# A change to a kernel

A Trainium2 kernel in raw Bass. Each change is traced through the code before it is run; then its result is given, and at the end why.

## The inputs

From the reference program:

~~~python
D_MODEL = 1024
BATCH = 1
SEQ = 256
DEPTH = 2
MIX_WIDTH = D_MODEL
POOL_WIDTH = MIX_WIDTH // 2
POOL_WINDOWS = (2, 4, 8, 16)
POOL_GROUPS = len(POOL_WINDOWS)
POOL_GC = POOL_WIDTH // POOL_GROUPS
N_HEADS = 4
QK_NOPE = 128
QK_ROPE = 64
V_HEAD = 128
QK_HEAD = QK_NOPE + QK_ROPE
MLA_WIDTH = N_HEADS * V_HEAD
Q_LORA = 384
KV_LORA = 256
ROPE_THETA = 10000.0
SOFTMAX_SCALE = 1.0 / math.sqrt(QK_HEAD)
Q_BLOCK = 128
IN_COLS = POOL_WIDTH + Q_LORA + KV_LORA + QK_ROPE
D_FF = 2816
N_SUBLAYERS = 3
EPS = 1e-6
DEPTH_2 = 1
D_MIX = D_MODEL
D_SSM = D_MIX // 2
D_ATTN = D_MIX - D_SSM
SSM_GROUP = 16
N_SSM_GROUPS = D_SSM // SSM_GROUP
SSM_STATE = 64
DT_MIN = 1e-3
DT_MAX = 1e-1
HEAD_DIM = 64
N_HEADS_2 = D_ATTN // HEAD_DIM
MOBA_BLOCK = 256
MOBA_TOPK = 3
Q_CHUNK = 16
D_FF_2 = -(-8 * D_MODEL // (3 * 256)) * 256
RMS_EPS = 1e-6
_first_inputs = second_inputs
_narrow_inputs = second_inputs
_drawn_inputs = setup_inputs
def setup_inputs(seed=0):
    out = dict(first_inputs(seed))
    for name, value in second_inputs(seed + 1).items():
        if name != "x":
            out[name + "_2"] = value
    return out
def setup_inputs(seed=0):
    import zlib
    import numpy as np
    out = dict(_drawn_inputs(seed))
    spreads = {}
    factors = {'q_a_norm': 3.371, 'ssm_a_re_2': 2.887}
    for name, (base, spread) in spreads.items():
        noise = np.random.default_rng([zlib.crc32(name.encode()), seed]).standard_normal(out[name].shape)
        drawn = base * np.exp(spread * noise) if base else spread * noise
        out[name] = __import__('jax').numpy.asarray(drawn.astype(out[name].dtype))
    for name, factor in factors.items():
        out[name] = (out[name] * factor).astype(out[name].dtype)
    return out
~~~

## The kernel

This version passes the check below. Parts that the changes do not touch are left out, as marked.

~~~python
import math
from contextlib import ExitStack
import numpy as np
import concourse.bass as bass
from concourse import mybir
F32 = mybir.dt.float32
F32R = mybir.dt.float32r
I32 = mybir.dt.int32
ALU = mybir.AluOpType
ACT = mybir.ActivationFunctionType
AX = mybir.AxisListType
P = 128
D = 1024
S = 256
TT = S // P
KC = D // P
FF = 2816
FB = FF // P
DEPTH = 2
# ... lines 20 to 23 left out
QCH, KVCH = 3, 2
# ... lines 25 to 40 left out
C_FREQ, C_SIGN, C_ARE, C_AIM, C_DT, C_ID = 0, 1, 2, 18, 34, 50
C_FOLD = C_ID + P
C_RATIO = C_FOLD + P
C_MASK = C_RATIO + 4 * PADT
C_BRE = C_MASK + 384
# ... lines 46 to 57 stand in the diff
        if n == parts - 1:
            out.append(float(np.float32(rest)))
        else:
            scale = 2.0 ** (bits - 1 - math.floor(math.log2(rest)))
            out.append(math.floor(rest * scale) / scale)
        rest -= out[-1]
    return out
class Steps:
    def __init__(self, engine, sem):
        self.engine, self.sem, self.n = engine, sem, 0
    def did(self, instruction):
        instruction.then_inc(self.sem, 1)
        self.n += 1
    def settle(self):
        self.engine.wait_ge(self.sem, self.n)
    def then(self, instruction):
        self.did(instruction)
        self.settle()
def program(nc, x_in, positions, consts, cols, rows, ada, ffn_gu, ffn_dn, mix_w, mix2_w, out):
    ctx = ExitStack()
    with ctx:
        def sem(name):
            return ctx.enter_context(nc.semaphore(name))
        def bank(name):
            return ctx.enter_context(nc.psum_tensor(name, [P, 512], F32))
# ... lines 83 to 88 left out
        hT = sb(ctx, "hT", [P, KC, S])
# ... lines 90 to 98 left out
        gate_b = sb(ctx, "gate_b", [P, D])
        cst = sb(ctx, "cst", [P, C_N])
        lc = sb(ctx, "lc", [P, L_N])
# ... lines 102 to 105 left out
        mod_raw = sb(ctx, "mod_raw", [P, 3 * DEPTH, 3 * KC])
        mods = sb(ctx, "mods", [P, 16])
        gg = sb(ctx, "gg", [P, KC])
        gs = sb(ctx, "gs", [P, KC])
# ... lines 110 to 113 left out
        mag = sb(ctx, "mag", [P, ST])
        cos1 = sb(ctx, "cos1", [P, ST])
        sin1 = sb(ctx, "sin1", [P, ST])
        cre = sb(ctx, "cre", [P, ST])
        cim = sb(ctx, "cim", [P, ST])
# ... lines 119 to 124 stand in the diff
        area = ExitStack()
        stage = sb(area, "stage", [P, STAGES, D])
        area.close()
        ecos = sb(ctx, "ecos", [P, ST, S])
        esin = sb(ctx, "esin", [P, ST, S])
        bbd = sb(ctx, "bbd", [P, 2, UT, 4, 2, 16])
        area = ExitStack()
        c_row = sb(area, "c_row", [P, D])
        area.close()
        row_b = sb(ctx, "row_b", [P, D])
# ... lines 135 to 141 left out
        pro = sb(work, "pro", [P, STAGES, D])
# ... lines 143 to 206 left out
        sig = hT[:, 0:UT, :]
        rmax2 = sb(work, "rmax2", [P, HEADS2, 2])
        negm2 = sb(work, "negm2", [P, HEADS2, 2])
        psum2, prec2 = (sp[:, r, :].rearrange("p (t h) -> p t h", t=2) for r in (5, 6))
        work.close()
        pos_i = hT[:, 3, :].bitcast(I32)
        gu_bank = [bank("gu_bank0"), bank("gu_bank1")]
        yb = [bank(f"y_bank{n}") for n in range(4)]
        tb = [bank("t_bank0"), bank("t_bank1")]
        zb = [*gu_bank, *tb]
        x_loaded, cst_loaded, masks_loaded, pos_loaded, lc_loaded, c_loaded = (
# ... lines 218 to 224 stand in the diff
        wg_loaded, rows_loaded, stored = sem("wg_loaded"), [sem("row_loaded0"), sem("row_loaded1")], sem("stored")
        dve_step, act_step, pool_step = sem("dve_step"), sem("act_step"), sem("pool_step")
        ones_set, c_ready, bbd_done = sem("ones_set"), sem("c_ready"), sem("bbd_done")
        prep_act, prep_args, prep_dve = sem("prep_act"), sem("prep_args"), sem("prep_dve")
        mod_done, gg_done = sem("mod_done"), sem("gg_done")
        x_ready, sq_done, part_done, ss_ps, rms_ready, t_ready = sem("x_ready"), sem("sq_done"), sem("part_done"), sem("ss_ps"), sem("rms_ready"), sem("t_ready")
        fsq_done, fpart_done, fss_ps, fms_ready, frms_ready, xf_ready, xf_ps, x_tok_copied = (
            sem("fsq_done"), sem("fpart_done"), sem("fss_ps"), sem("fms_ready"), sem("frms_ready"), sem("xf_ready"), sem("xf_ps"), sem("x_tok_copied"))
        x_tok_ready, tok_rooted, xn_ready, tr_ready, hT_ready = sem("x_tok_ready"), sem("tok_rooted"), sem("xn_ready"), sem("tr_ready"), sem("hT_ready")
        hT_hi_done, hT_lo_done = sem("hT_hi_done"), sem("hT_lo_done")
        gu_hi_done, gu_lo_done, dn_hi_done, dn_lo_done = sem("gu_hi_done"), sem("gu_lo_done"), sem("dn_hi_done"), sem("dn_lo_done")
        gu1_hi_half = sem("gu1_hi_half")
        gu_ps, silu_done, prod_done, act_hi_done, act_done, dn_used, y_ps = (
            sem("gu_ps"), sem("silu_done"), sem("prod_done"), sem("act_hi_done"), sem("act_done"), sem("dn_used"), sem("y_ps"))
        tile_ps, tile_out, wout_done, mix_done = sem("tile_ps"), sem("tile_out"), sem("wout_done"), sem("mix_done")
        w_hi_done, w_lo_done = sem("w_hi_done"), sem("w_lo_done")
        sq_ready, lat_ss, lat_rooted, lat_done = sem("sq_ready"), sem("lat_ss"), sem("lat_rooted"), sem("lat_done")
        kr_turned, kr_ps, kr_ready, qr_ready, diff_ready = sem("kr_turned"), sem("kr_ps"), sem("kr_ready"), sem("qr_ready"), sem("diff_ready")
        sc_ps, sm_done, negm_ready, p_ready, pn_ready = sem("sc_ps"), sem("sm_done"), sem("negm_ready"), sem("p_ready"), sem("pn_ready")
        tables_done, bb_ps, bb_done, bu_ps, bu_used, scanned, turned, states_done, c_ps, skip_done, v_used = (
            sem("tables_done"), sem("bb_ps"), sem("bb_done"), sem("bu_ps"), sem("bu_used"), sem("scanned"), sem("turned"), sem("states_done"),
            sem("c_ps"), sem("skip_done"), sem("v_used"))
        gelu_done, glu_ps, sig_done, glu_done, sq2_done, ssm_ss, ssm_rooted, mix2_done = (
            sem("gelu_done"), sem("glu_ps"), sem("sig_done"), sem("glu_done"), sem("sq2_done"), sem("ssm_ss"), sem("ssm_rooted"), sem("mix2_done"))
        sc2_ps, sm2_done, negm2_done, p2_done, pt_ps, pt_out, o_ps, o_done, o_rooted, on_done, ot_ps, kz_zero = (
            sem("sc2_ps"), sem("sm2_done"), sem("negm2_done"), sem("p2_done"), sem("pt_ps"), sem("pt_out"), sem("o_ps"), sem("o_done"),
            sem("o_rooted"), sem("on_done"), sem("ot_ps"), sem("kz_zero"))
        post_sq, post_rooted = sem("post_sq"), sem("post_rooted")
        block = ctx.enter_context(nc.Block())
        def half(b):
            return slice(512 * b, 512 * (b + 1))
        def tok(t):
            return slice(P * t, P * (t + 1))
# ... lines 258 to 264 stand in the diff
            for kind, k in MOD_ORDER:
                if q < MOD_COLS[kind]:
# ... lines 267 to 273 stand in the diff
        def split_used(l, m):
            if m < SPLITS - KC:
                q = ZT + 8
                return tile_ps, TILES * l + [*range(1, ZT + 1), ZT + 3, ZT + 6, q, q + HEADS, q + HEADS + POOLG + TT][m]
            return wout_done, (KC - 1) * l + m - (SPLITS - KC) + 1
        def split_used2(m):
            if m < 12:
                return tile_ps, TILES * DEPTH + m + 1
            if m < 15:
                return v_used, m - 11
            if m == 15:
                return tile_ps, TILES * DEPTH + 14
            return wout_done, (KC - 1) * DEPTH + m - 15
# ... lines 287 to 306 left out
        def _(sp_):
            def load_gu(g, b):
                sp_.dma_start(raw_gu[:, b, :], ffn_gu[g]).then_inc(gu_loaded[b], 16)
            def load_dn(g, b):
                sp_.dma_start(raw_dn[:, b, :], ffn_dn[g]).then_inc(dn_loaded[b], 16)
            def next_block(base, n, b):
                sp_.wait_ge(gu_lo_done, base + n + 1)
                load_gu(base + n + 2, b)
                sp_.wait_ge(dn_lo_done, base + n + 1)
# ... lines 316 to 322 left out
            def units(src, at, which, used):
                for n in which:
                    if n >= RING:
                        sp_.wait_ge(*used(n - RING))
                    sp_.dma_start(ring[:, n % RING, :], src[at + n])\
# ... lines 328 to 330 left out
                    if n == POOL_UNIT:
                        return tile_ps, TILES * l + ZT + 8 + HEADS + POOLG
                    return w_lo_done, SPLITS * l + n - (n > POOL_UNIT) + 1
                return used
            def mixer2_used(n):
# ... lines 336 to 357 stand in the diff
                first_blocks(2 * FB * l)
# ... lines 359 to 365 stand in the diff
            units(mix2_w, 0, range(RING, 19), mixer2_used)
            sp_.wait_ge(sc2_ps, HEADS2)
            for n in range(2):
                sp_.dma_start(wg[:, 2 * n:2 * n + 2, :], mix2_w[UNITS2 + n].rearrange("p (c n) -> p c n", c=2)).then_inc(wg_loaded, 16)
            units(mix2_w, 0, range(19, UNITS2), mixer2_used)
            sp_.wait_ge(o_ps, HEADS2)
            for n, to in enumerate((row_b, gate_b)):
                sp_.dma_start(to[:, :], rows[n + 1:n + 2].to_broadcast([P, D])).then_inc(rows_loaded[n], 16)
            ffn_loads(4 * FB)
            for t in range(TT):
                for b in range(2):
                    sp_.wait_ge(x_tok_ready, 2 * TT + 2 * t + b + 1)
                    sp_.dma_start(out.rearrange("(t p) d -> p t d", p=P)[:, t, half(b)], x_tok[:, t, half(b)]).then_inc(stored, 16)
            sp_.wait_ge(stored, 16 * 2 * TT)
        @block.gpsimd
        def _(pool):
            step = Steps(pool, pool_step)
            pool.memset(ones[:, :], 1.0).then_inc(ones_set, 1)
# ... lines 384 to 390 stand in the diff
            pool.wait_ge(prep_dve, 1)
            pool.wait_ge(masks_loaded, 16)
            step.did(pool.memset(bbd[:, :, :, :, :, :], 0.0))
            step.then(pool.memset(cz[:, :, :, :, :], 0.0))
            bre, bim = (cst[:, c:c + 256].rearrange("p (s h) -> p s h", h=16) for c in (C_BRE, C_BIM))
            c_re, c_im = (cst[:, c:c + 256].rearrange("p (s h) -> p s h", h=16) for c in (C_CRE, C_CIM))
# ... lines 397 to 399 left out
            for r, (fr, fi, op) in enumerate(((bre, bim, ALU.subtract), (bim, bre, ALU.add))):
# ... lines 401 to 406 left out
            for n, (src, sign) in enumerate(((c_re, 1.0), (c_im, -1.0))):
                for g in range(2):
                    rows_ = slice(64 * g, 64 * g + 64)
                    step.then(pool.tensor_scalar(cz[rows_, n, :, g, :], src[rows_], sign, None, ALU.mult))
# ... lines 411 to 413 left out
            pool.wait_ge(tile_ps, TILES * DEPTH + 3)
# ... lines 415 to 418 left out
            for s in range(ST):
# ... lines 420 to 426 left out
                pool.tensor_tensor(mc[:, s % 2, 0, :], mc[:, s % 2, 0, :], ms[:, s % 2, 1, :], ALU.subtract).then_inc(states_done, 1)
                pool.tensor_tensor(mc[:, s % 2, 1, :], mc[:, s % 2, 1, :], ms[:, s % 2, 0, :], ALU.add).then_inc(states_done, 1)
        @block.tensor
        def _(pe):
            def sums(kt):
# ... lines 432 to 440 stand in the diff
            def sums_weighted():
                pe.wait_ge(fpart_done, 1)
                for c in (0, 4, 5, 6, 7):
                    if c:
                        pe.wait_ge(fsq_done, c + 1)
                    last = pe.matmul(gu_bank[1][:, 0:S], ones[:, :], hT[:, c, :], start=c == 0, stop=c == KC - 1)
                last.then_inc(fss_ps, 1)
            def clear(bank_):
                pe.matmul(bank_[:, :], zero[:, 0:1].to_broadcast([P, P]), zero[:, 0:1].to_broadcast([P, 512]), start=True, stop=False)
            def transposes():
                for t in range(TT):
                    for c in range(KC):
                        if c % 4 == 0:
                            pe.wait_ge(xn_ready, 2 * t + c // 4 + 1)
                        last = pe.transpose(yb[c // 2][:, S * (c % 2) + P * t:S * (c % 2) + P * (t + 1)], xn[:, t, tok(c)], ident)
# ... lines 456 to 468 left out
            def by_chunk(kt, targets):
                for c in range(KC):
                    pe.wait_ge(hT_hi_done, KC * kt + c + 1)
                    if c < KC - 1:
# ... lines 473 to 476 left out
                        pe.wait_ge(hT_lo_done, KC * kt + c + 1)
                        for to, w, _, _, _ in targets:
                            pe.matmul(to, w(c)[0], hT_lo[:, c, :], start=False, stop=False)
                    else:
                        pe.wait_ge(hT_lo_done, KC * kt + c + 1)
# ... lines 482 to 485 left out
            def ffn(f, pair):
# ... lines 487 to 541 left out
                kt = 3 * (f // 2) + 2 * (f % 2)
# ... lines 543 to 567 left out
            def mixer(l):
# ... lines 569 to 613 left out
                for g, sums in enumerate((sumA[:, 0], sumB[:, 0], sumA[:, 2], sumB[:, 2])):
                    to = tile_bank()
                    pe.matmul(to[:, 0:S], ring[:, POOL_UNIT % RING, tok(g)], sums[:, PADT:PADT + S], start=True, stop=True).then_inc(tile_ps, 1)
# ... lines 617 to 656 left out
                def head_out(h, turned_at):
# ... lines 658 to 660 left out
                    pe.matmul(to[:, P:S], v[:, 1, tok(h)], pT[:, h, S:S + P], start=False, stop=True).then_inc(tile_ps, 1)
# ... lines 662 to 675 left out
                w_last = mix_chunk(KC - 1)
                for dc in range(KC):
                    if dc >= 3:
                        last = w_out_part(KC - 2, w, dc)
                        if dc == KC - 1:
# ... lines 681 to 693 stand in the diff
                    clear(bank_)
                ffn(2 * l + 1, True)
                sums(3 * l + 3)
                if l < DEPTH - 1:
                    pe.wait_ge(prod_done, FB * (2 * l + 2))
                    pe.wait_ge(rms_ready, 3 * l + 4)
                    for bank_ in gu_bank:
                        clear(bank_)
            sums_weighted()
            base = TILES * DEPTH
            pe.wait_ge(bbd_done, 1)
            pe.wait_ge(x_ready, KC * NORMS)
            for r in range(2):
                for u in range(UT):
                    last = pe.transpose(yb[2 + r][:, tok(u)], bbd[:, r, u, :, :, :].rearrange("p j g h -> p (j g h)"), ident)
                last.then_inc(bb_ps, 1)
            def col_tile(n):
# ... lines 711 to 714 left out
                product(zb[n % 4][:, 0:S], split_unit(DEPTH, n)).then_inc(tile_ps, 1)
# ... lines 716 to 851 left out
        def _(act):
# ... lines 853 to 856 left out
            def squares(kt):
                for c in range(KC):
                    if kt:
                        act.wait_ge(x_ready, KC * (kt - 1) + c + 1)
                    else:
                        act.wait_ge(x_loaded, 16)
                    act.activation(sq_x[:, c, :], x[:, c, :], ACT.Square).then_inc(sq_done, 1)
                    if kt == NORMS:
                        act.activation(hT[:, c, :], x[:, c, :], ACT.Square, scale=lc[:, B_FIN + c:B_FIN + c + 1]).then_inc(fsq_done, 1)
            def root(kt):
                act.wait_ge(ss_ps, kt + 1)
                act.activation(rmsT[:, :], ss_bank(kt), ACT.Sqrt, bias=eps, scale=1.0 / D).then_inc(rms_ready, 1)
            def shifted(kt):
                act.wait_ge(mod_done, kt + 1)
                for c in range(KC):
                    act.wait_ge(t_ready, KC * kt + c + 1)
                    act.activation(hT_hi[:, c, :], hT[:, c, :], ACT.Identity, bias=mods[:, KC + c:KC + c + 1]).then_inc(hT_hi_done, 1)
            def tok_norm():
                for t in range(TT):
# ... lines 876 to 881 left out
                    act.activation(rms[:, t:t + 1], b, ACT.Sqrt, bias=a, scale=1.0 / D).then_inc(tok_rooted, 1)
            def tok_scaled(gain):
                def hi(n):
                    act.activation(hT_hi[:, ht_step(n), :], hT[:, ht_step(n), :], ACT.Copy).then_inc(hT_hi_done, 1)
# ... lines 886 to 909 left out
            def split_block0(f):
                act.wait_ge(gu_loaded[0], 8 * FB * f + 16)
                act.activation(gu_hi[:, 0, :, :, :].rearrange("p h c n -> p (h c n)"), raw_gu[:, 0, :], ACT.Copy).then_inc(gu_hi_done, 1)
# ... lines 913 to 916 left out
            def ffn(f, before_last=None):
# ... lines 918 to 928 left out
                def silu(n):
# ... lines 930 to 933 left out
                    act.activation(sg[:, b, :], gu_bank[b][:, 0:S], ACT.Silu).then_inc(silu_done, 1)
# ... lines 935 to 947 left out
            def mixer(l):
# ... lines 949 to 988 left out
                for g in range(POOLG):
                    mixed(g, scale=lc[:, L_PSC + g:L_PSC + g + 1])
# ... lines 991 to 1004 left out
                    if h == 2:
                        split(l, SPLITS - KC + SLOTS + 3)
                    mixed(POOLG + h - 1)
                mixed(POOLG + HEADS - 1)
# ... lines 1009 to 1016 stand in the diff
            act.wait_ge(prep_args, 1)
            act.activation(mag[:, :], sp[:, 1, :], ACT.Exp).then_inc(prep_act, 1)
            for to, arg in ((sin1, sp[:, 3, :]), (cos1, sp[:, 4, :]), (sinT, hT[:, 0, :]), (cosT, hT[:, 1, :])):
# ... lines 1020 to 1029 stand in the diff
                split(l, 0)
                split(l, 1)
                act.wait_ge(dn_used, (FB - 1) * 2 * l + FB - 2)
                split(l, 2)
                table(ACT.Sqrt)
                squares(3 * l + 1)
                root(3 * l + 1)
                shifted(3 * l + 1)
                mixer(l)
                split_block0(2 * l + 1)
                split_block1(2 * l + 1)
                squares(3 * l + 2)
                root(3 * l + 2)
                shifted(3 * l + 2)
                if l < DEPTH - 1:
                    ffn(2 * l + 1, lambda: split_block0(2 * l + 2))
                    split_block1(2 * l + 2)
                else:
# ... lines 1048 to 1052 left out
                    act.wait_ge(lc_loaded, 16 * DEPTH + 16)
# ... lines 1054 to 1059 left out
            act.activation(ma[:, 1, :], ma[:, 0, :], ACT.Sqrt, bias=eps, scale=1.0 / D).then_inc(frms_ready, 1)
            for c in range(KC):
                act.wait_ge(t_ready, KC * NORMS + c + 1)
                act.activation(hT_hi[:, c, :], hT[:, c, :], ACT.Copy).then_inc(hT_hi_done, 1)
# ... lines 1064 to 1123 left out
            for e in range(UT):
                act.wait_ge(glu_ps, e + 1)
                act.activation(sig[:, e, :], yb[e][:, 0:S], ACT.Sigmoid, bias=lc[:, B_GLU + e:B_GLU + e + 1]).then_inc(sig_done, 1)
# ... lines 1127 to 1136 left out
            def post_norm(n, banks):
                for t in range(TT):
# ... lines 1139 to 1147 left out
                    act.activation(rms[:, t:t + 1], b, ACT.Sqrt, bias=a, scale=1.0 / D).then_inc(post_rooted, 1)
# ... lines 1149 to 1157 left out
        def _(dve):
            step = Steps(dve, dve_step)
            summing = Steps(dve, mod_step)
            def turn_into(r, r_cos, angle, tmp):
                pi = 3.1415925
                step.then(dve.tensor_scalar(tmp, angle, 1 / TWO_PI, ROUND, ALU.mult, ALU.add))
                step.then(dve.tensor_scalar(tmp, tmp, -ROUND, None, ALU.add))
                for n, piece in enumerate(split_two_pi(4, 9)):
                    step.then(dve.scalar_tensor_tensor(r, tmp, -piece, r if n else angle, ALU.mult, ALU.add))
                step.then(dve.tensor_scalar(r, r, pi, -pi, ALU.min, ALU.max))
                step.then(dve.tensor_scalar(tmp, r, math.pi / 2, -TWO_PI, ALU.is_gt, ALU.mult))
                step.then(dve.scalar_tensor_tensor(r_cos, r, math.pi / 2, tmp, ALU.add, ALU.add))
                return dve.tensor_scalar(r_cos, r_cos, pi, -pi, ALU.min, ALU.max)
            def column(q):
                kind, k, at = piece_of(q)
                if q < PRO:
                    dve.wait_ge(pro_loaded[q], 16)
                else:
                    dve.wait_ge(ada_loaded[q % STAGES], 16 * ((q - PRO) // STAGES + 1))
                to = at + (MOD_COLS["m"] if kind == "g" else 0)
                summing.did(dve.scalar_tensor_tensor(mod_slot(q), mod_slot(q), 1.0, c_row[:, :], ALU.mult, ALU.mult, accum_out=mod_raw[:, k, to:to + 1]))
# ... lines 1179 to 1191 stand in the diff
                step.then(dve.tensor_tensor(gg[:, :], mod_raw[:, k, 2 * KC:3 * KC], lc[:, at:at + KC], ALU.add))
                dve.tensor_scalar(gg[:, :], gg[:, :], 1.0 if m == 1 else 0.5, None, ALU.mult).then_inc(gg_done, 1)
            def partial(kt, n):
                a, b = ((0, 1), (2, 3), (0, 2))[n]
                if n < 2:
                    dve.wait_ge(sq_done, KC * kt + b + 1)
                else:
                    step.settle()
                last = dve.tensor_tensor(sq_x[:, a, :], sq_x[:, a, :], sq_x[:, b, :], ALU.add)
                if n < 2:
                    step.did(last)
                else:
                    last.then_inc(part_done, 1)
            def partial_weighted(n):
# ... lines 1206 to 1208 left out
                else:
                    step.settle()
                last = dve.tensor_tensor(hT[:, a, :], hT[:, a, :], hT[:, b, :], ALU.add)
# ... lines 1212 to 1215 left out
            def root(kt):
                dve.wait_ge(rms_ready, kt + 1)
                step.then(dve.reciprocal(rstdT[:, :], rmsT[:, :]))
            def scaled(kt, c, by):
                dve.scalar_tensor_tensor(hT[:, c, :], x[:, c, :], gs[:, c:c + 1], by, ALU.mult, ALU.mult).then_inc(t_ready, 1)
            def shifted_lo(kt, c):
                dve.wait_ge(hT_hi_done, KC * kt + c + 1)
# ... lines 1223 to 1237 left out
            def tok_scaled(gain):
                def whole(j):
                    dve.wait_ge(tr_ready, j + 1)
                    for c in (2 * j, 2 * j + 1):
                        dve.tensor_scalar(hT[:, c, :], yb[j][:, S * (c % 2):S * (c % 2 + 1)], gain[:, c:c + 1], None, ALU.mult).then_inc(hT_ready, 1)
                def lo(n):
                    dve.wait_ge(hT_hi_done, HT_TOK + n + 1)
                    chunks = ht_step(n)
                    dve.tensor_tensor(hT_lo[:, chunks, :], hT[:, chunks, :], hT_hi[:, chunks, :].bitcast(F32), ALU.subtract).then_inc(hT_lo_done, 1)
# ... lines 1247 to 1261 left out
            def split_block0(f):
                split_gu(FB * f, 0)
# ... lines 1264 to 1269 left out
            def ffn(f, pair, beside, before_last, between):
# ... lines 1271 to 1274 left out
                def product(n):
                    b = n % 2
                    dve.wait_ge(silu_done, base + n + 1)
                    dve.tensor_tensor(prod[:, b, :], sg[:, b, :], gu_bank[b][:, S:2 * S], ALU.mult).then_inc(prod_done, 1)
# ... lines 1279 to 1306 left out
            def residual(k):
                dve.wait_ge(gg_done, k + 1)
                for c in range(KC):
                    dve.wait_ge(y_ps, KC * k + bank_full(c, k % 3 == 1))
                    dve.scalar_tensor_tensor(x[:, c, :], y_part(c, k % 3 == 1), gg[:, c:c + 1], x[:, c, :], ALU.mult, ALU.add).then_inc(x_ready, 1)
# ... lines 1312 to 1322 left out
            def mixer(l):
                base = TILES * l
                dve.wait_ge(masks_loaded, 16)
                def lo(m):
                    split(l, m, m + (m >= POOL_UNIT))
                def root(a):
                    dve.wait_ge(lat_rooted, 2 * l + a + 1)
                    step.then(dve.reciprocal(lat_rms[:, a, :], lat_rms[:, a, :]))
                def latent(a):
                    first, count, at = ((0, QCH, L_QN), (QCH, KVCH, L_KVN))[a]
# ... lines 1333 to 1353 left out
                sums = (sumA[:, 0], sumB[:, 0], sumA[:, 2], sumB[:, 2])
# ... lines 1355 to 1376 left out
                def masked(h):
                    dve.wait_ge(sc_ps, HEADS * l + h + 1)
                    dve.tensor_tensor(pm[:, h, :], zb[(ZT + 18 + h) % 4][:, 0:384], mask, ALU.add).then_inc(sm_done, 1)
# ... lines 1380 to 1388 left out
                def mixed(c):
                    dve.wait_ge(tile_out, base + (ZT + 8 + HEADS + c + 1 if c < POOLG else TILES - (5, 3, 1, 0)[c - POOLG]))
                    dve.tensor_tensor(hT_lo[:, c, :], hT[:, c, :], hT_hi[:, c, :].bitcast(F32), ALU.subtract).then_inc(mix_done, 1)
# ... lines 1392 to 1425 left out
                    if h == 1:
                        lo(18)
                lo(19)
                lo(20)
                lo(21)
# ... lines 1431 to 1446 stand in the diff
                step.did(dve.tensor_tensor(nr, mag[:, :], cos1[:, :], ALU.mult))
                step.did(dve.tensor_tensor(li, mag[:, :], sin1[:, :], ALU.mult))
                step.did(dve.tensor_tensor(den, a_re, a_re, ALU.mult))
                step.did(dve.tensor_tensor(sp[:, 3, :], a_im, a_im, ALU.mult))
                step.then(dve.tensor_scalar(sinT[:, :], sinT[:, :], cst[:, C_SIGN:C_SIGN + 1], None, ALU.mult))
                step.did(dve.tensor_scalar(nr, nr, -1.0, None, ALU.add))
                step.then(dve.tensor_tensor(den, den, sp[:, 3, :], ALU.add))
                step.did(dve.reciprocal(den, den))
                step.did(dve.tensor_tensor(sp[:, 3, :], nr, a_re, ALU.mult))
                step.did(dve.tensor_tensor(sp[:, 4, :], li, a_im, ALU.mult))
                step.did(dve.tensor_tensor(sp[:, 5, :], li, a_re, ALU.mult))
                step.then(dve.tensor_tensor(sp[:, 6, :], nr, a_im, ALU.mult))
                step.did(dve.tensor_tensor(sp[:, 3, :], sp[:, 3, :], sp[:, 4, :], ALU.add))
                step.then(dve.tensor_tensor(sp[:, 5, :], sp[:, 5, :], sp[:, 6, :], ALU.subtract))
                step.did(dve.tensor_tensor(cre[:, :], sp[:, 3, :], den, ALU.mult))
                dve.tensor_tensor(cim[:, :], sp[:, 5, :], den, ALU.mult).then_inc(prep_dve, 1)
# ... lines 1463 to 1503 left out
            def first_beside(l):
                first = first_col("g", 3 * l)
                def beside(n):
                    if l == 0 and n == 0:
                        coefficients()
                    if n:
                        at = first + 2 * (n - 1) + n // 2
                        for q in range(at, at + 2 + n % 2):
                            column(q)
# ... lines 1513 to 1515 left out
            def second_beside(l):
                first = first_col("g", 3 * l + 2)
                def beside(n):
                    if 1 <= n <= (12 if l == 0 else 4):
                        for q in range(2):
                            column(first + 2 * (n - 1) + q)
                    elif l == 1 and n > 4:
                        tables(n - 5)
                    if n == 13:
# ... lines 1525 to 1544 stand in the diff
            for h in range(2):
                split_block1(0, h)
            def modulation(l, m):
                gains(l, m)
                shifts(l, m)
            def next_layer(l):
                split_block0(2 * l)
                modulation(l, 0)
            def final_gains():
                dve.wait_ge(lc_loaded, 16 * DEPTH + 16)
                step.did(dve.tensor_tensor(gs[:, :], lc[:, B_FIN:B_FIN + KC], lc[:, B_MIX:B_MIX + KC], ALU.mult))
            for l in range(DEPTH):
# ... lines 1557 to 1586 left out
            def mix_lo(c):
                dve.wait_ge(hT_hi_done, KC * NORMS + c + 1)
                dve.tensor_tensor(hT_lo[:, c, :], hT[:, c, :], hT_hi[:, c, :].bitcast(F32), ALU.subtract).then_inc(hT_lo_done, 1)
# ... lines 1590 to 1597 left out
            for c in range(KC):
                dve.scalar_tensor_tensor(x[:, c, :], x[:, c, :], lc[:, B_FIN + c:B_FIN + c + 1], rstdT[:, :], ALU.mult, ALU.mult).then_inc(xf_ready, 1)
# ... lines 1600 to 1603 left out
            def skip(u):
                dve.wait_ge(c_ps, 4 * u + 4)
                dve.scalar_tensor_tensor(y2[:, u, :], u2[:, u, :], lc[:, B_SKIP + u:B_SKIP + u + 1], yb[2 + u % 2][:, 0:S],
                                         ALU.mult, ALU.add).then_inc(skip_done, 1)
# ... lines 1608 to 1647 left out
            def mix_halves(c):
                pair = slice(c, c + 2)
                step.then(dve.tensor_copy(hT_hi[:, pair, :], hT[:, pair, :]))
                dve.tensor_tensor(hT_lo[:, pair, :], hT[:, pair, :], hT_hi[:, pair, :].bitcast(F32), ALU.subtract).then_inc(mix2_done, 1)
# ... lines 1652 to 1691 left out
def tiles_of(w):
    return w.reshape(KC, P, -1, P).transpose(2, 1, 0, 3)
def columns(v):
    return np.asarray(v).reshape(-1, P).T
def kernel(**inputs):
    import concourse.bacc as bacc
    from concourse.bass_utils import run_bass_kernel_spmd
    a = {k: np.asarray(v) for k, v in inputs.items()}
    f32 = np.float32
    def ffn_weights(kind):
        first = [a[f"ffn{n}_w_{kind}"][l] for l in range(DEPTH) for n in (1, 2)]
        return [*first, a[f"w_{kind}_2"][0]]
    gu = np.empty((NFFN, FB, P, 2, KC, P), f32)
    dn = np.empty((NFFN, FB, P, D), f32)
    for f, (g, u, d) in enumerate(zip(*map(ffn_weights, ("gate", "up", "down")))):
        gu[f, :, :, 0], gu[f, :, :, 1], dn[f] = tiles_of(g), tiles_of(u), d.reshape(FB, P, D)
    ada = []
    for kind, k in MOD_ORDER:
# ... lines 1710 to 1716 stand in the diff
    q_cols = np.arange(HEADS * 192).reshape(HEADS, 192)
    rope = q_cols[:, 128:]
    q_cols = np.concatenate([q_cols[:, :128].ravel(), rope.ravel(), np.roll(rope, 32, 1).ravel()])
    kv_cols = np.arange(HEADS * 256).reshape(HEADS, 2, P).transpose(1, 0, 2).ravel()
    mix = np.zeros((DEPTH, UNITS, P, D), f32)
    for l in range(DEPTH):
        mix[l, :ZT] = tiles_of(a["w_in"][l][:, z_cols]).reshape(ZT, P, D)
        q = a["w_q_b"][l][:, q_cols].reshape(QCH, P, 8, P).transpose(1, 2, 0, 3).reshape(P, QCH, D)
        mix[l, ZT:ZT + QCH] = q.transpose(1, 0, 2)
        kv = a["w_kv_b"][l][:, kv_cols].reshape(KVCH, P, 2, HEADS, P)
        mix[l, ZT + QCH] = kv[:, :, 0].transpose(1, 2, 0, 3).reshape(P, D)
        mix[l, POOL_UNIT + 1] = kv[:, :, 1].transpose(1, 0, 2, 3).reshape(P, D)
        mix[l, POOL_UNIT, :, :512] = a["pool_w"][l].transpose(1, 0, 2).reshape(P, 512)
        mix[l, UNITS - KC:] = a["w_out"][l].reshape(KC, P, D)
    mix = mix.reshape(DEPTH * UNITS, P, D)
    w_in = a["w_in_2"][0]
    mix2 = np.empty((UNITS2 + 2, P, D), f32)
    mix2[:12] = tiles_of(w_in[:, :1536]).reshape(12, P, D)
    mix2[12:16] = w_in[:, 1536:].reshape(4, 2, P, 512).transpose(0, 2, 1, 3).reshape(4, P, D)
    mix2[16:UNITS2] = np.roll(a["w_out_2"][0].reshape(KC, P, D), UT, 0)
    mix2[UNITS2:] = a["w_glu_2"][0].reshape(2, 2, P, 512).transpose(0, 2, 1, 3).reshape(2, P, D)
    consts = np.zeros((P, C_N), f32)
    consts[:, C_FREQ] = np.tile((1.0 / (f32(10000.0) ** (np.arange(0, 64, 2, dtype=f32) / f32(64)))).astype(f32), 4)
    consts[:, C_SIGN] = np.tile(np.repeat([-1.0, 1.0], 32), 2)
    consts[:, C_ARE:C_ARE + ST] = columns(a["ssm_a_re_2"][0])
    consts[:, C_AIM:C_AIM + ST] = columns(a["ssm_a_im_2"][0])
    consts[:, C_DT:C_DT + ST] = columns(np.repeat(a["ssm_log_dt_2"][0], 64))
    for g in range(POOLG):
        w = 2 ** (g + 1)
        consts[:, C_RATIO + PADT * g:C_RATIO + PADT * (g + 1)] = w / np.minimum(np.arange(PADT) + 1, w)
    tri = np.where(np.arange(P)[:, None] >= np.arange(P)[None, :], 0.0, MASKED)
    consts[:, C_MASK:C_MASK + P] = consts[:, C_MASK + S:C_MASK + S + P] = tri
    consts[:, C_ID:C_ID + P] = np.eye(P)
    consts[:, C_FOLD:C_FOLD + P] = np.tile(np.eye(P // 2), (2, 2))
# ... lines 1751 to 1757 stand in the diff
            cols[l, :, L_ADA + 24 * m:L_ADA + 24 * m + 24] = columns(b[m, [1, 0, 2]])
        for m, name in enumerate(("ffn1_norm", "mix_norm", "ffn2_norm")):
            cols[l, :, L_NORM + KC * m:L_NORM + KC * (m + 1)] = columns(a[name][l])
        cols[l, :, L_PSC:L_PSC + 4] = columns(a["pool_scale"][l])
        cols[l, :, L_QN:L_QN + QCH] = columns(a["q_a_norm"][l])
        cols[l, :, L_KVN:L_KVN + KVCH] = columns(a["kv_a_norm"][l])
    for at, name in ((B_MIX, "g_pre_mix_2"), (B_FFN, "g_pre_ffn_2"), (B_SSM, "g_ssm_out_2"), (B_ATT, "g_attn_out_2"), (B_GLU, "b_glu_2"), (B_SKIP, "ssm_d_2"), (B_FIN, None)):
        got = columns(a[name][0] if name else a["final_norm"])
        cols[DEPTH, :, at:at + got.shape[1]] = got
    rows = np.stack([a["c"][0], a["g_post_mix_2"][0], a["g_post_ffn_2"][0]])
    nc = bacc.Bacc("TRN2", target_bir_lowering=False, num_devices=1)
    arrays = {
        "x_in": a["x"][0].T, "positions": a["positions"], "consts": consts, "cols": cols, "rows": rows, "ada": ada,
        "ffn_gu": gu.reshape(NFFN * FB, P, 2 * KC * P), "ffn_dn": dn.reshape(NFFN * FB, P, D), "mix_w": mix, "mix2_w": mix2,
    }
    arrays = {k: np.ascontiguousarray(v) for k, v in arrays.items()}
    aps = [nc.dram_tensor(k, v.shape, mybir.dt.from_np(v.dtype), kind="ExternalInput").ap() for k, v in arrays.items()]
    out = nc.dram_tensor("x_out", (S, D), F32, kind="ExternalOutput").ap()
# ... lines 1776 to 1778 left out
~~~

## The check

Each version is built for the chip and then run in the instruction-level simulator with its race detector on. The run must end, and the outputs must be finite and agree with the reference within bounds. A version can fail by a data race, a semaphore race, a deadlock, NaN or inf, wrong values, a read of memory that it has not written, or a refusal by the build. The simulator fills memory that was never written with NaN and refuses most reads of bytes that still belong to an earlier tile.

## Change 1, to the kernel above

~~~diff
--- before.py
+++ after.py
@@ -46,12 +46,14 @@
 C_BIM, C_CRE, C_CIM = C_BRE + 256, C_BRE + 512, C_BRE + 768
 C_N = C_BRE + 1024
 L_ADA, L_NORM, L_PSC, L_QN, L_KVN, L_N = 0, 72, 96, 100, 103, 105
+L_C = L_N
 B_MIX, B_FFN, B_SSM, B_ATT, B_GLU, B_SKIP, B_FIN = 0, 8, 16, 20, 24, 28, 32
 MOD_ORDER = (("m", 0), ("g", 0), ("m", 1), ("m", 2), ("g", 1), ("g", 2), ("m", 3), ("g", 3), ("m", 4), ("m", 5), ("g", 4), ("g", 5))
 MOD_COLS = {"m": 16, "g": 8}
 COLS = 144
 STAGES = 8
 PRO = 16
+PRO_ORDER = (0, 1, 4, 5, 2, 3, 6, 7)
 def split_two_pi(parts, bits):
     rest, out = TWO_PI, []
     for n in range(parts):
@@ -119,6 +121,7 @@
         cz = sb(ctx, "cz", [P, 2, ST, 2, 16])
         sp = sb(ctx, "sp", [P, 8, ST])
         wpow = sp
+        c_act = cz[:, 0, 0, 0, 0:KC]
         ident = cst[:, C_ID:C_ID + P]
         fold = cst[:, C_FOLD:C_FOLD + P]
         mask = cst[:, C_MASK:C_MASK + 384]
@@ -218,7 +221,7 @@
             sem("x_loaded"), sem("cst_loaded"), sem("masks_loaded"), sem("pos_loaded"), sem("lc_loaded"), sem("c_loaded"))
         pro_loaded = [sem(f"pro_loaded{n}") for n in range(PRO)]
         ada_loaded = [sem(f"ada_loaded{n}") for n in range(STAGES)]
-        mod_step = sem("mod_step")
+        mod_step, shift_ps = sem("mod_step"), sem("shift_ps")
         gu_loaded = [sem("gu_loaded0"), sem("gu_loaded1")]
         dn_loaded = [sem("dn_loaded0"), sem("dn_loaded1")]
         unit_loaded = [sem(f"unit_loaded{n}") for n in range(RING)]
@@ -258,7 +261,7 @@
         def half_block(h):
             return slice(KC * P * h, KC * P * (h + 1))
         def mod_slot(q):
-            return pro[:, q, :] if q < STAGES else stage[:, q % STAGES, :]
+            return pro[:, PRO_ORDER[q], :] if q < STAGES else stage[:, q % STAGES, :]
         def first_col(kind, k):
             return sum(MOD_COLS[a] for a, _ in MOD_ORDER[:MOD_ORDER.index((kind, k))])
         def piece_of(q):
@@ -267,7 +270,7 @@
                     return kind, k, q
                 q -= MOD_COLS[kind]
         def summed_at(kind, k):
-            return first_col(kind, k) + MOD_COLS[kind]
+            return first_col(kind, k) + MOD_COLS[kind] - KC
         def unit_loaded_at(mixer, n):
             slot = n % RING
             return unit_loaded[slot], 16 * (-(-(UNITS - slot) // RING) * mixer + n // RING + 1)
@@ -336,22 +339,22 @@
                 return w_lo_done, SPLITS * DEPTH + n + 1
             def columns_of(q):
                 sp_.dma_start(mod_slot(q), ada[q]).then_inc(pro_loaded[q], 16)
-            sp_.dma_start(cst[:, 0:C_RATIO], consts[:, 0:C_RATIO]).then_inc(cst_loaded, 16)
             sp_.dma_start(c_row[:, :], rows[0:1].to_broadcast([P, D])).then_inc(c_loaded, 16)
+            sp_.dma_start(c_act, cols[0, :, L_C:L_C + KC]).then_inc(c_loaded, 16)
+            sp_.dma_start(cst[:, 0:C_ID], consts[:, 0:C_ID]).then_inc(cst_loaded, 16)
             sp_.dma_start(pos_i, positions.to_broadcast([P, S])).then_inc(pos_loaded, 16)
-            sp_.dma_start(lc[:, :], cols[0]).then_inc(lc_loaded, 16)
+            sp_.dma_start(lc[:, :], cols[0, :, 0:L_N]).then_inc(lc_loaded, 16)
             for q in range(STAGES):
                 columns_of(q)
-            sp_.dma_start(x[:, :, :], x_in.rearrange("(c p) s -> p c s", p=P)).then_inc(x_loaded, 16)
-            for q in range(STAGES, STAGES + 4):
-                columns_of(q)
-            load_gu(0, 0)
-            for q in range(STAGES + 4, PRO):
-                columns_of(q)
+                columns_of(STAGES + q)
+                if q == 2:
+                    sp_.dma_start(x[:, :, :], x_in.rearrange("(c p) s -> p c s", p=P)).then_inc(x_loaded, 16)
+                elif q == 3:
+                    load_gu(0, 0)
             load_gu(1, 1)
             for g in range(2):
                 load_dn(g, g)
-            sp_.dma_start(cst[:, C_RATIO:C_N], consts[:, C_RATIO:C_N]).then_inc(masks_loaded, 16)
+            sp_.dma_start(cst[:, C_ID:C_N], consts[:, C_ID:C_N]).then_inc(masks_loaded, 16)
             for l in range(DEPTH):
                 ffn_loads(2 * FB * l)
                 units(mix_w, UNITS * l, range(RING), mixer_used(l))
@@ -359,7 +362,7 @@
                 units(mix_w, UNITS * l, range(RING, UNITS), mixer_used(l))
                 ffn_loads(2 * FB * l + FB)
                 sp_.wait_ge(gg_done, 3 * l + 3)
-                sp_.dma_start(lc[:, :], cols[l + 1]).then_inc(lc_loaded, 16)
+                sp_.dma_start(lc[:, :], cols[l + 1, :, 0:L_N]).then_inc(lc_loaded, 16)
                 if l == DEPTH - 1:
                     units(mix2_w, 0, range(RING), mixer2_used)
                 first_blocks(2 * FB * l + FB)
@@ -384,7 +387,10 @@
             pool.memset(tiny[:, 0:1], EPS).then_inc(ones_set, 1)
             pool.memset(zero[:, :].bitcast(F32), 0.0).then_inc(ones_set, 1)
             def fetch(q):
-                pool.wait_ge(mod_step, q - STAGES + 1)
+                if q < PRO + STAGES:
+                    pool.wait_ge(shift_ps, q - PRO + 1)
+                else:
+                    pool.wait_ge(mod_step, q - STAGES + 1 - KC)
                 pool.dma_start(stage[:, q % STAGES, :], ada[q]).then_inc(ada_loaded[q % STAGES], 16)
             for q in range(PRO, 96):
                 fetch(q)
@@ -432,9 +438,10 @@
                 to = ss_bank(kt)
                 if kt and kt % 3 != 2:
                     pe.wait_ge(prod_done, FB * (2 * (kt // 3) + (kt % 3 > 0)) - 1)
-                pe.wait_ge(part_done, kt + 1)
-                for c in (0, 4, 5, 6, 7):
-                    if c:
+                if kt:
+                    pe.wait_ge(part_done, kt)
+                for c in (0, 4, 5, 6, 7) if kt else range(KC):
+                    if c or not kt:
                         pe.wait_ge(sq_done, KC * kt + c + 1)
                     last = pe.matmul(to, ones[:, :], sq_x[:, c, :], start=c == 0, stop=c == KC - 1)
                 last.then_inc(ss_ps, 1)
@@ -681,13 +688,21 @@
                             last.then_inc(wout_done, 1)
                     w_out_part(KC - 1, w_last, dc, dc % 2 == 1).then_inc(y_ps, 1)
             pe.wait_ge(ones_set, 3)
-            pe.wait_ge(cst_loaded, 16)
-            sums(0)
+            pe.wait_ge(c_ready, 2)
+            clear(gu_bank[1])
+            for n in range(KC):
+                pe.wait_ge(pro_loaded[STAGES + n], 16)
+                for c in range(KC):
+                    last = pe.matmul(gu_bank[1][:, c:c + 1], mod_slot(STAGES + n)[:, tok(c)], c_act[:, n:n + 1], start=False, stop=n == KC - 1 and c == KC - 1)
+                last.then_inc(shift_ps, 1)
+                if n == 4:
+                    sums(0)
             pe.wait_ge(rms_ready, 1)
             clear(gu_bank[0])
             for l in range(DEPTH):
                 ffn(2 * l, l > 0)
                 sums(3 * l + 1)
+                pe.wait_ge(masks_loaded, 16)
                 mixer(l)
                 sums(3 * l + 2)
                 for bank_ in gu_bank:
@@ -1009,8 +1024,9 @@
                 assert seen[0] == TILES
                 table(ACT.Sqrt)
                 split(l, SPLITS - 1)
-            act.wait_ge(c_loaded, 16)
+            act.wait_ge(c_loaded, 32)
             act.activation(c_row[:, :], c_row[:, :], ACT.Silu).then_inc(c_ready, 1)
+            act.activation(c_act, c_act, ACT.Silu).then_inc(c_ready, 1)
             act.wait_ge(cst_loaded, 16)
             act.activation(sp[:, 0, :], cst[:, C_DT:C_DT + ST], ACT.Exp).then_inc(prep_act, 1)
             act.wait_ge(ones_set, 2)
@@ -1020,10 +1036,11 @@
                 act.activation(to[:, :], arg, ACT.Sin).then_inc(prep_act, 1)
             table(ACT.Sqrt)
             squares(0)
-            act.wait_ge(mod_step, STAGES)
+            act.wait_ge(mod_step, 4)
             split_block0(0)
             root(0)
             shifted(0)
+            act.wait_ge(mod_step, STAGES)
             split_block1(0)
             for l in range(DEPTH):
                 ffn(2 * l)
@@ -1179,13 +1196,18 @@
             def gains(l, m):
                 k, at = 3 * l + m, L_ADA + 3 * KC * m
                 dve.wait_ge(lc_loaded, 16 * l + 16)
-                dve.wait_ge(mod_step, first_col("m", k) + KC)
+                dve.wait_ge(mod_step, first_col("m", k) + KC if k == 0 else first_col("m", k))
                 step.then(dve.tensor_tensor(mods[:, 0:KC], mod_raw[:, k, 0:KC], lc[:, at:at + KC], ALU.add))
                 step.did(dve.scalar_tensor_tensor(gs[:, :], mods[:, 0:KC], 1.0, lc[:, L_NORM + KC * m:L_NORM + KC * m + KC], ALU.add, ALU.mult))
             def shifts(l, m):
                 k, at = 3 * l + m, L_ADA + 3 * KC * m + KC
-                dve.wait_ge(mod_step, summed_at("m", k))
-                dve.tensor_tensor(mods[:, KC:2 * KC], mod_raw[:, k, KC:2 * KC], lc[:, at:at + KC], ALU.add).then_inc(mod_done, 1)
+                if k:
+                    dve.wait_ge(mod_step, summed_at("m", k))
+                    raw = mod_raw[:, k, KC:2 * KC]
+                else:
+                    dve.wait_ge(shift_ps, KC)
+                    raw = gu_bank[1][:, 0:KC]
+                dve.tensor_tensor(mods[:, KC:2 * KC], raw, lc[:, at:at + KC], ALU.add).then_inc(mod_done, 1)
             def gate(l, m):
                 k, at = 3 * l + m, L_ADA + 3 * KC * m + 2 * KC
                 dve.wait_ge(mod_step, summed_at("g", k))
@@ -1431,16 +1453,17 @@
                 for c in range(POOLG, KC):
                     mixed(c)
                 lo(22)
-            dve.wait_ge(cst_loaded, 16)
             a_re, a_im = cst[:, C_ARE:C_ARE + ST], cst[:, C_AIM:C_AIM + ST]
-            dve.wait_ge(prep_act, 1)
-            step.did(dve.tensor_tensor(sp[:, 1, :], a_re, sp[:, 0, :], ALU.mult))
-            step.then(dve.tensor_tensor(sp[:, 2, :], a_im, sp[:, 0, :], ALU.mult))
-            step.did(turn_into(sp[:, 3, :], sp[:, 4, :], sp[:, 2, :], sp[:, 5, :]))
-            dve.wait_ge(pos_loaded, 16)
-            step.then(dve.tensor_copy(hT[:, 4, :], pos_i))
-            step.then(dve.tensor_scalar(hT[:, 2, :], hT[:, 4, :], cst[:, C_FREQ:C_FREQ + 1], None, ALU.mult))
-            turn_into(hT[:, 0, :], hT[:, 1, :], hT[:, 2, :], hT[:, 5, :]).then_inc(prep_args, 1)
+            def turns():
+                dve.wait_ge(cst_loaded, 16)
+                dve.wait_ge(prep_act, 1)
+                step.did(dve.tensor_tensor(sp[:, 1, :], a_re, sp[:, 0, :], ALU.mult))
+                step.then(dve.tensor_tensor(sp[:, 2, :], a_im, sp[:, 0, :], ALU.mult))
+                step.did(turn_into(sp[:, 3, :], sp[:, 4, :], sp[:, 2, :], sp[:, 5, :]))
+                dve.wait_ge(pos_loaded, 16)
+                step.then(dve.tensor_copy(hT[:, 4, :], pos_i))
+                step.then(dve.tensor_scalar(hT[:, 2, :], hT[:, 4, :], cst[:, C_FREQ:C_FREQ + 1], None, ALU.mult))
+                turn_into(hT[:, 0, :], hT[:, 1, :], hT[:, 2, :], hT[:, 5, :]).then_inc(prep_args, 1)
             def coefficients():
                 dve.wait_ge(prep_act, 6)
                 nr, li, den = sp[:, 0, :], sp[:, 1, :], sp[:, 2, :]
@@ -1525,20 +1548,21 @@
                         gate(l, 2)
                 return beside
             dve.wait_ge(c_ready, 1)
-            for q in range(12):
+            column(0)
+            turns()
+            for q in range(1, 4):
                 column(q)
-            for n in range(3):
-                partial(0, n)
-            column(12)
-            column(13)
+            split_block0(0)
+            column(4)
+            column(5)
+            root(0)
+            column(6)
+            column(7)
+            gains(0, 0)
             dve.wait_ge(prep_act, 6)
-            gains(0, 0)
-            root(0)
+            step.settle()
             for c in range(KC):
                 scaled(0, c, rstdT[:, :])
-            split_block0(0)
-            column(14)
-            column(15)
             shifts(0, 0)
             for c in range(KC):
                 shifted_lo(0, c)
@@ -1710,7 +1734,7 @@
         l, m = divmod(k, 3)
         w = a["ada_w"][l].T.reshape(9, KC, P, D)
         for part in (3 * m + 1, 3 * m) if kind == "m" else (3 * m + 2,):
-            ada += list(w[part])
+            ada += list(w[part]) if len(ada) != KC else list(a["ada_w"][0][:, 0:D].reshape(KC, P, D))
     ada = np.stack(ada)
     kr = np.arange(1152, 1216)
     z_cols = np.concatenate([np.arange(512, 1152), np.arange(512), kr, np.roll(kr, 32)])
@@ -1751,7 +1775,8 @@
     for at, name, order in ((C_BRE, "ssm_b_re_2", None), (C_BIM, "ssm_b_im_2", None), (C_CRE, "ssm_c_re_2", 1), (C_CIM, "ssm_c_im_2", 1)):
         w = a[name][0].transpose(0, 2, 1) if order else a[name][0]
         consts[:, at:at + 256] = w.reshape(ST, P, 16).transpose(1, 0, 2).reshape(P, 256)
-    cols = np.zeros((DEPTH + 1, P, L_N), f32)
+    cols = np.zeros((DEPTH + 1, P, L_N + KC), f32)
+    cols[0, :, L_C:L_C + KC] = columns(a["c"][0])
     for l in range(DEPTH):
         b = a["ada_b"][l].reshape(3, 3, D)
         for m in range(3):
~~~

### Trace

1. Inventory in diff order.
 - Constants: `L_C = L_N`, `PRO_ORDER`.
 - `c_act` is a view of the first eight floats of `cz`.
 - New semaphore `shift_ps`.
 - `mod_slot` permutes the `pro` slots. `summed_at` drops by KC.
 - Sync queue: `c_act` is loaded on `c_loaded`, `cst` is split at `C_ID` instead of `C_RATIO`, `lc` loads are cut to `L_N`, and prologue loads are interleaved.
 - Pool: `fetch` waits on `shift_ps`, then on a shifted `mod_step`.
 - PE: `sums(0)` uses all eight squares. Columns 8..15 become matmuls into `gu_bank[1]`. A `masks_loaded` wait stands before the mixer.
 - ACT: `c_loaded` at 32, a second Silu, `mod_step` at 4 and later at 8.
 - DVE: `gains` and `shifts` change counts and source, `turns()` moves after column 0, and `partial(0, n)` goes.
 - Host: `ada[8:16]` takes another layout, and `cols` is wider by KC.

2. Does the host layout match the matmul? For the first "m" entry, part 1 is added while `len(ada)` is 0, then part 0 at `len(ada) == KC`, which takes `ada_w[0][:, 0:D].reshape(KC, P, D)`. Row 128n+p is the input and the column is the output. PE forms, for chunk c and output m, the sum over n and p of `slot[p, 128c+m] * c_act[p, n]`. `columns(c[0])` puts c[128n+p] at [p, n]. That is the shift for chunk c, partition m, the layout of `mods[:, KC+c]`. Length 8 occurs once, so no other part is altered.

3. Operands: lhsT is [128,128], rhs [128,1], output [128,1] in PSUM, all fp32. `clear(gu_bank[1])` sets the bits over all 512 columns with zeros after `ones_set` 3. The later matmuls have start=False and add. Does the interposed `sums(0)` at n=4, whose first matmul has start=True, wipe this sum? The body of `ss_bank` is left out. The wait `prod_done ≥ FB*(...) - 1` for kt%3 != 2 covers product 20, which is on bank 0, and the passing code clears only `gu_bank[0]` after `rms_ready`. Both point to `gu_bank[0]` for kt=0. The Trainium skill's PSUM page says a first matmul clears only its own 2 KiB bank in the quadrants it writes, so bank 1 keeps its sum.

4. `c_act` bytes: a DMA writes them, ACT waits `c_loaded` 32 (both DMAs in full) and applies Silu, and PE waits `c_ready` 2. Both increments come from ACT in queue order. DVE needs only the first, for `c_row`. Can the Pool memset of `cz` hit them early? Pool runs all fetches first, and `fetch(23)` waits `shift_ps` 8, which follows the final matmul reading `c_act`. Ordered.

5. Stage slots. Columns 8..15 use stage 0..7. `fetch(16)` into slot 0 waits `shift_ps` 1, after n=0. `fetch(23)` waits 8. `fetch(24)` into slot 0 waits `mod_step ≥ 24-8+1-8 = 9`: eight summed columns 0..7 plus column 16, its previous user. `fetch(95)` waits 80, and column 87 is the 80th sum. All exact.

6. Counts. `gains` at k=0 waits 8, the scales. For k=1, `first_col("m",1)` is 24 and scales end at q=31, so the sum count is 32-8 = 24. `summed_at("m",1)` is 24+16-8 = 32. `summed_at("g",0)` is 16+8-8 = 16, the count after column 23. The total is 88. Printed waits stay within it; any wait in the omitted `tables` is not visible. `mod_raw[:, 0, 8:16]` is never written now. Its reader was `shifts(0,0)`, which now takes `gu_bank[1][:, 0:KC]` after `shift_ps` 8. Gains read 0:8 and gates 16:24, so no unwritten read follows.

7. `pro` aliasing. ACT now writes `gu_hi[:, 0]` after four columns, which occupied slots 0,1,4,5. One block of [2, 8, 128] floats is 8 KiB, two slots of 4 KiB. If `gu_hi` covers slots 0..3 and `gu_lo` 4..7, block 0 lies on 0,1 and 4,5, exactly those freed. Block 1 lies on 2,3,6,7, and ACT waits `mod_step` 8 before `split_block1(0)`. The allocation lines are left out, but the permutation fits this layout. DVE's low half follows `gu_hi_done`, which follows `mod_step` 4, so the in-place column writes are complete.

8. The square sums. `sums(0)` waits `sq_done` 1..8 and reads raw squares. With partials for kt=0 gone, `part_done` reaches kt at norm kt, and `pe.wait_ge(part_done, kt)` agrees. `squares(1)` rewrites `sq_x` only after `x_ready`, which comes after the first FFN output and hence after `sums(0)`.

9. Moved constant tail. `ident` and `fold` now arrive with `masks_loaded`. Printed PE uses of `ident` are in the final transposes and the `bbd` stage; the mixer sits behind the new wait. `C_FREQ`, `C_SIGN`, A and dt are at columns below 50 and come with `cst_loaded`. Pool and the DVE mixer wait for `masks_loaded`. `cols[0, :, 0:L_N]` has 105 columns, the width of `lc`.

10. Deadlock walk. Sync issues its prologue without waits. ACT: Silus, Exp, then waits `prep_args`. DVE: column 0, then `turns` needs only `prep_act` 1 from ACT, and sets `prep_args`. ACT reaches `squares(0)`, then `mod_step` 4. DVE does columns 1..3, then `split_block0(0)`, which needs ACT's high half, available after `mod_step` 4. DVE columns 4,5, then `root(0)` needs `rms_ready`, from ACT after `ss_ps`. PE gives that after pro loads 8..12 and eight squares. DVE columns 6,7, gains, scaled; PE completes `shift_ps` 8; `shifts` releases ACT's `shifted(0)`. ACT then waits `mod_step` 8, already met. No cycle.

11. hT overwrites: `scaled` writes `hT[:, 0]` and `hT[:, 1]`, which ACT reads for Sin. `dve.wait_ge(prep_act, 6)` now stands after `gains` yet before `scaled`, and `step.settle()` publishes `gs`. `rstdT` was settled in `root`. Closed.

12. Can PE reuse `gu_bank[1]` while DVE reads it? Between the shift sums and `ffn(0, False)` only bank 0 is cleared. `by_chunk` waits `hT_hi_done`, which ACT gives after `mod_done` 1, the DVE read's own increment. Any bank 1 write following the first chunk wait is ordered. The order inside `ffn` is left out; that external clear of bank 0 alone suggests block 0 runs first and block 1 restarts its bank later.

13. Weighing: values, counts and waits all agree in printed code. The riskiest new access is DVE's read of `gu_bank[1]`, closed before by `dve.wait_ge(shift_ps, KC)` and after by `act.wait_ge(mod_done, kt + 1)` feeding `hT_hi_done`. Remaining doubt lies in the unseen `ffn` opening, the `pro` layout and `tables`. The forecast is a pass.

Verdict before the run: it passes the check (chance of passing: 83 in 100).

### Result

The version passed the check.

## Why change 1 passed

A near version failed with a data race:

~~~text
RaceCondition: Single-core race (core 0)
READ(gs) without proper synchronization with prior op WRITE(gs) which is DVE instruction #36, but this READ is only synchronized with DVE instructions through #35.
Prior Instruction I-13602 : DVE TensorScalarPtr wait:S[dve_step]>=25 out=[dt.float32@gs_set:[[8, 128], [1, 8]]] in=[dt.float32@mods_set:[[16, 128], [1, 8]], 1, dt.float32@lc_set+72:[[105, 128], [1, 8]]] op0=AluOpType.add reverse0=False op1=AluOpType.mult reverse1=False apply_transpose=False is_tensor_scalar_addr=False is_scalar_tensor_tensor=True is_tensor_tensor_scan=False negate_second_output=False  update:S[dve_step]++1
[cut]
~~~

From that version to this one:

~~~diff
--- before.py
+++ after.py
@@ -1561,4 +1561,5 @@
             gains(0, 0)
             dve.wait_ge(prep_act, 6)
+            step.settle()
             for c in range(KC):
                 scaled(0, c, rstdT[:, :])
~~~

`gains(0, 0)` ends with `step.did(...)`, which increments `dve_step` for the write of `gs` without waiting for it. `scaled` then reads `gs[:, c:c + 1]` as a pointer scalar. Before the change, `root(0)` stood between them, and its `step.then(dve.reciprocal(...))` waited for the whole count, `gs` included. The change moves `root(0)` ahead of `gains(0, 0)`, so that cover is gone. `dve.wait_ge(prep_act, 6)` counts ACT's work only. The added `step.settle()` waits for `dve_step` to reach the count that includes the `gs` write.

The near version lacks only that line. Its message names the `gs` write, I-13602, as DVE instruction #36 and says that the read is synchronized only through #35. That write's own `dve_step>=25` covers earlier steps. The reader is not named; it is likely the first `scaled`.

The deciding rule, that a DVE read after a DVE write needs synchronization that covers the write, comes from the message. The Trainium skill's VectorE page agrees: program order and DRAIN do not make the read safe, and a [P,1] statistic used as the next op's scalar was read stale. That page also says that one intervening DVE op removes the effect, so on a chip the first `scaled` is the one exposed (not run).

The trace in hindsight. The forecast was right. Step 11 decided it: `step.settle()` publishes `gs`, and `root` had already settled `rstdT`. It did not mention that the moved `root(0)` used to give this cover.

Step 4 is false in "Pool runs all fetches first": the printed loop before the `cz` memset is `range(PRO, 96)`, while `COLS` is 144. Its conclusion stands, since `fetch(23)` is in that loop.

Step 6 is false in "The total is 88": 144 columns less 8 give 136 sums; 88 is the count after column 95. "Printed waits stay within it" is false for 88 too: `gains(1, 1)` waits for `first_col("m", 4)`, which is 96, and `gate(1, 2)` for 136. They stay within 136.

Steps 3, 7 and 12 rested on left-out lines (`ss_bank`, the `pro` layout, the opening of `ffn`). The pass settles those doubts, and the one about `tables`, for the checker only.

To carry over. When DVE steps are reordered, check for each `step.did` write which later settle covered its reader, and whether that settle still stands between them; a wait on another engine's semaphore does not replace it unless that engine had waited for the write before it signalled.
